# A change to a kernel

A Trainium2 kernel in raw Bass. Each change is traced through the code before it is run; then its result is given, and at the end why.

## The inputs

From the reference program:

~~~python
D_MODEL = 1024
BATCH = 1
SEQ = 1024
DEPTH = 1
CHUNK = 64
HEAD_DIM = 64
EPS = 1e-6
ROPE_THETA = 10000.0
A_HEADS = 4
A_LEFT_CHUNKS = 8
A_BAND = (A_LEFT_CHUNKS + 1) * CHUNK
REL_CLIP = 128
B_HEADS = 4
IDX_HEADS = 4
IDX_DIM = 64
TOPK_MAX = 256
Q_BLOCK = 128
C_WIDTH = 512
C_BLOCKS = 8
C_BLOCK_DIM = C_WIDTH // C_BLOCKS
C_CONV = 4
LRU_C = 8.0
N_BRANCH = 3
A_WIDTH = A_HEADS * HEAD_DIM
B_WIDTH = B_HEADS * HEAD_DIM
MIX_WIDTH = A_WIDTH + B_WIDTH + C_WIDTH
D_FF = -(-8 * D_MODEL // (3 * 256)) * 256
IN_SPLITS = (A_WIDTH, A_WIDTH, A_WIDTH,
             B_WIDTH, B_WIDTH, B_WIDTH,
             IDX_HEADS * IDX_DIM, IDX_DIM, IDX_HEADS,
             C_WIDTH, C_WIDTH,
             N_BRANCH * D_MODEL)
D_IN = sum(IN_SPLITS)
DEPTH_2 = 2
GRID_W = 64
CTX_LEN = 256
NEG = -1e30
ROPE_DIM = 64
A_HEADS_2 = 8
A_KV_HEADS = 2
A_HEAD_DIM = ROPE_DIM
A_WINDOW = 128
B_HEAD_DIM = ROPE_DIM
C_HEADS = 4
C_Q_RANK = 256
C_KV_RANK = 128
C_NOPE_DIM = 128
C_ROPE_DIM = ROPE_DIM
def setup_inputs(seed=0):
    out = dict(first_inputs(seed))
    for name, value in second_inputs(seed + 1).items():
        if name != "x":
            out[name + "_2"] = value
    return out
def setup_inputs(seed=0):
    import zlib
    import numpy as np
    out = dict(_drawn_inputs(seed))
    spreads = {}
    factors = {'g_mix': 4.74,
     'qk_gain_a': 8.0,
     'rel_bias': 8.0,
     'qk_gain_b': 8.0,
     'g_idx_k': 8.0,
     'conv_b': 2.806,
     'lru_ba': 8.0,
     'lru_bx': 8.0,
     'b_gate': 8.0,
     'g_ffn': 3.933,
     'ev_norm_g_2': 8.0,
     'ev_b_ada_2': 3.501,
     'ev_a_sink_2': 8.0,
     'ev_b_lambda_2': 8.0,
     'ev_b_subln_g_2': 8.0,
     'od_norm_g_2': 8.0,
     'od_b_ada_2': 5.267,
     'od_c_q_norm_g_2': 8.0,
     'od_c_kv_norm_g_2': 8.0,
     'od_d_rpb_2': 64.0,
     'final_norm_g_2': 9.018}
    for name, (base, spread) in spreads.items():
        noise = np.random.default_rng([zlib.crc32(name.encode()), seed]).standard_normal(out[name].shape)
        drawn = base * np.exp(spread * noise) if base else spread * noise
        out[name] = jnp.asarray(drawn.astype(out[name].dtype))
    for name, factor in factors.items():
        out[name] = (out[name] * factor).astype(out[name].dtype)
    return out
~~~

## The kernel

This version passes the check below. Parts that the changes do not touch are left out, as marked.

~~~python
import numpy as np
import concourse.bass as bass
from concourse import mybir
F = mybir.dt.float32
R = mybir.dt.float32r
ACT = mybir.ActivationFunctionType
ALU = mybir.AluOpType
AX = mybir.AxisListType
P = 128
T = 1024
TC = 1280
EPS = 1e-6
NEG = -1e30
# ... lines 14 to 24 stand in the diff
    tiles += [(f"{x}{m}", 8, 128) for x in ("ea", "oa") for m in range(24)]
    tiles += [("aq0", 8, 128), ("ak0", 8, 128)]
    pairs = ["a0", "a1", "b0", "b1"]
    for n, x in enumerate(pairs):
# ... lines 29 to 65 left out
    at, out = 0, {}
    for name, kt, m in weight_tiles():
# ... lines 68 to 77 left out
    at, out = 0, {}
# ... lines 79 to 92 left out
    def says(self, signal, key):
        signal.count += signal.by
        if signal.by == 1:
            self.n += 1
            who, n = self.name, self.n
            self.newest = (signal, key)
        else:
            who, n = signal, signal.count
        signal.table[key] = (signal.count, who, n, dict(self.seen))
        return signal.sem, signal.by
    def wait_ge(self, signal, key):
        if key not in signal.known:
            assert not self.e.real, key
            return
        count, who, n, past = signal.known[key]
        if self.seen.get(who, 0) >= n:
            return
        if self.e.real:
            self.e.engine.wait_ge(signal.sem, count)
        for x, m in past.items():
            if self.seen.get(x, 0) < m:
                self.seen[x] = m
        self.seen[who] = n
# ... lines 116 to 131 left out
        self.nc, self.at, self.n, self.marks = nc, (nc.sbuf_base + 63) // 64 * 64, 0, []
# ... lines 133 to 145 left out
        self.at = self.marks.pop()
    def over(self, at):
        self.marks.append(self.at)
        self.at = at
# ... lines 150 to 152 left out
        self.mem = mem
# ... lines 154 to 156 left out
        self.mem.at = self.mem.marks.pop()
class Step:
    def __init__(self, kind, **what):
        self.kind = kind
# ... lines 161 to 167 left out
MOVES, GATE_STORES, RING = 12, 4, 2
# ... lines 169 to 177 left out
        self.move = [Signal(nc, f"move{n}", 16) for n in range(MOVES)]
        self.gate_store = [Signal(nc, f"gate_store{n}", 16) for n in range(GATE_STORES)]
        self.raw = [Signal(nc, f"raw{n}", 16) for n in range(2)]
        self.ring = [Signal(nc, f"ring{n}", 16) for n in range(RING)]
# ... lines 182 to 188 left out
        self.nc, self.S, self.steps, self.n = nc, S, [], 0
        self.PS = nc.alloc_psum_tensor("PS", [P, 4096], F)
        self.bank_free = [[] for _ in range(8)]
# ... lines 192 to 195 left out
    def id(self):
        self.n += 1
        return self.n
    def add(self, kind, **what):
        self.steps.append(Step(kind, **what))
    def bank(self, b):
        return self.PS[:, 512 * b:512 * b + 512]
    def take(self, banks=None):
        if banks:
            b = banks[self.fill_turns % len(banks)]
            self.fill_turns += 1
        else:
            b = self.turns % 6
            self.turns += 1
        return b
    def move(self, out, in_, after=(), on="pool"):
        n = self.id()
        if on == "act":
            slot = self.gate_stores % GATE_STORES
            self.gate_stores += 1
            signal, before = self.S.gate_store[slot], self.gates_moved[slot]
            self.gates_moved[slot] = (signal, n)
        else:
            slot = self.moves % MOVES
            self.moves += 1
            signal, before = self.S.move[slot], self.moved[slot]
            self.moved[slot] = (signal, n)
        self.add("move", on=on, out=out, in_=in_, after=list(after), before=before, signal=signal, n=n)
        self.pending.append((signal, n))
        return (signal, n)
# ... lines 226 to 232 left out
        for _ in range(n):
# ... lines 234 to 238 left out
        for _ in self.jobs:
# ... lines 240 to 243 left out
        self.hi, self.lo, self.p0, self.p1, self.a = hi, lo, p0, p1, a
# ... lines 245 to 252 left out
class Attention:
    def __init__(self, p, mem, s_banks, pt_banks, o_banks, fill_banks, E, second=()):
        self.p, self.S = p, p.S
# ... lines 256 to 259 left out
        self.sums = [mem([P, 8]) for _ in self.E]
# ... lines 261 to 265 left out
    def use(self, E, free=()):
# ... lines 267 to 300 left out
        E, sums = self.E[e], self.sums[e]
# ... lines 302 to 312 left out
    def soft3(self, f):
        E = f["E"]
# ... lines 315 to 389 left out
        first, last, written = {}, {}, {}
# ... lines 391 to 405 left out
    def run(self, units, ready, fill=None, head=0, tail=None, rest=None):
# ... lines 407 to 478 left out
    def finish(self, late):
        u, f = late
        self.soft3(f)
        if f is u["fronts"][-1]:
            while self.todo:
                self.step()
            for part in u.get("parts", [u]):
                self.queue(part)
class Crossed:
    def __init__(self, p, mem, ring, o_banks, fill_banks, np=2):
        self.p, self.S, self.PS = p, p.S, p.PS
        self.ring, self.o_banks, self.fill_banks = ring, o_banks, fill_banks
        self.P = [mem([P, 2, 512]) for _ in range(np)]
# ... lines 492 to 494 left out
        self.U, self.L, self.G = (self.scratch[:, i, :] for i in range(3))
        self.p_free, self.h_free = [[] for _ in self.P], [[], []]
        self.u_free = []
        self.nr = self.nx = 0
# ... lines 499 to 511 left out
        r, at, free = self.next_ring()
# ... lines 513 to 524 left out
    def tops(self, mm, m, after, m_free, mw=None, mc=None, sinks=(), sink=None, p_=None, ph=None, pl=None):
        r, at, free = self.next_ring()
        n = self.p.id()
        S = self.S
        rows = mm.shape[1]
# ... lines 530 to 537 left out
        r, at, free = self.next_ring()
        n = self.p.id()
        passes = []
        for y, q0, w, c in segments:
# ... lines 542 to 549 left out
        for c, w, L, X in masks:
# ... lines 551 to 556 left out
        src = self.PS[:, at[0]:at[0] + 1024].rearrange("p (a c) -> p a c", a=2)[:, :, 0:w]
        P_, h_, l_ = self.P[i][:, :, 0:w], self.h[j][:, :, 0:w], self.l[j][:, :, 0:w]
        before = self.h_free[j]
# ... lines 560 to 568 left out
    def gather(self, x, q0, values, first, last, after, extra=None):
# ... lines 570 to 580 left out
        free = [t for b in self.o_banks for t in self.p.bank_free[b]] if first else []
        self.p.add("gather", x=x["n"], lead=lead, rest=rest, free=free, after=list(after))
        self.last_pv = (self.S.pv, ("x", x["n"]))
    def settle(self, w, gate=None, gate_there=(), y=None, y_free=(), then=None):
# ... lines 585 to 587 left out
        U, L, G = self.U[:, 0:w], self.L[:, 0:w], self.G[:, 0:w]
# ... lines 589 to 608 left out
    def run(self, chunks, keys, queries, ext, sm, values, after, v_after, fill=None, extra=None, settled=None, hook=None, end=None):
# ... lines 610 to 620 left out
        for q0, w, steps in chunks:
# ... lines 622 to 645 left out
def schedule(nc, S, w, vec_d, cst_d, tab_d, xT, ctxT, biasA, biasD, lruw, out):
    W_AT, _ = weight_offsets()
    V_AT, NVEC = offsets(VECS)
    C_AT, NCST = offsets(CONSTS)
    p = Plan(nc, S)
    mem = Memory(nc)
    PS, bank, bank_free, take, move = p.PS, p.bank, p.bank_free, p.take, p.move
    x1_d = nc.dram_tensor("x1_scratch", [8, P, T], F, kind="Internal").ap()
# ... lines 654 to 657 left out
    Hh = mem([P, 8, TC], R)
    Hl = mem([P, 8, TC], R)
    h_end = mem.at
    NRAW, NSPL = 2, 2
    raw = [mem([P, 1024]) for _ in range(NRAW)]
    whi = [mem([P, 1024], R) for _ in range(NSPL)]
    wlo = [mem([P, 1024], R) for _ in range(NSPL)]
# ... lines 665 to 667 left out
    tabs = mem([P, 2, T])
    small = mem([P, 49])
    rc, lam_t, nsink, epst = small[:, 0:32], small[:, 32:40], small[:, 40:48], small[:, 48:49]
    mods = {kind: (mem([P, 24, 2]), mem([P, 8, 2])) for kind in ("ev", "od")}
    csil = mem([P, 16])
    def vc(name, i=0, n=1):
        a = V_AT[name][0] + i
        return vec[:, a:a + n]
    def cc(name, r=P, n=None):
        a, m = C_AT[name]
        return cst[0:r, a:a + (n or m)]
    ident = cc("ident")
# ... lines 680 to 686 stand in the diff
        while st["load"] < min(upto, len(order)):
            i = st["load"]
            name, kt, m = order[i]
            s = i % NRAW
            at = W_AT[name][0]
            p.add("wload", i=i, out=raw[s][:, 0:kt * m], in_=w[at:at + P * kt * m].rearrange("(p c) -> p c", p=P),
                  signal=S.raw[s], free=raw_free[s])
            st["load"] += 1
    def w_prep(upto):
        while st["prep"] < min(upto, len(order)):
# ... lines 697 to 709 stand in the diff
        assert order[i][0] == name, (order[i], name)
        st["use"] += 1
        _, kt, m = order[i]
        w_load(i + NRAW)
        w_prep(i + ahead)
# ... lines 715 to 723 left out
    def linear_steps(name, rhs, chunks, evac, rows=P, banks=None, ahead=2, ks=None):
        get, kt, release, split_w = w_get(name, ahead)
        for n, (t0, tn) in enumerate(chunks):
            b = take(banks)
            o = bank(b)[0:rows, 0:tn]
            for i, k in enumerate(ks or range(kt)):
                X, after = rhs(k, t0, tn)
                p.add("lin", key=(name, t0), k=i, L=get(k), X=X, o=o, weights=split_w, free=bank_free[b] if i == 0 else [],
                      after=after, last=i == kt - 1)
                if i == kt - 1:
                    done = (S.lin, (name, t0))
                    bank_free[b] = evac(o, t0, tn, done)
                    if n == len(chunks) - 1:
                        release(done)
                yield
    def linear(*args, **kw):
        for _ in linear_steps(*args, **kw):
            pass
    def two_sets(jobs, first, then, side, **kw):
        for name, rhs, evac in jobs:
            linear(name, rhs, first + then, evac, **kw)
        finish(side)
    def finish(steps):
        for _ in steps:
            pass
# ... lines 749 to 755 left out
    def split_pair(jobs, first, side, marks):
        done = 0
        gens = [linear_steps(name, h_rhs, chunks, evac, ahead=2 - n) for n, (name, chunks, evac) in enumerate(jobs)]
# ... lines 759 to 771 left out
    h_ready = {}
    def h_rhs(k, t0, tn):
        return (Hh[:, k, t0:t0 + tn], Hl[:, k, t0:t0 + tn]), h_ready.get((k, t0), [])
    def split(hi, lo, src, after=()):
        n = p.id()
        p.add("split", n=n, hi=hi, lo=lo, src=src, after=list(after))
        return [(S.lo, n)]
    class Squares:
        def __init__(self, rs, sq):
            self.rs, self.sq = rs, sq
            self.free, self.n, self.t = [[] for _ in sq], 0, {}
            self.behind = None
        def add(self, c, x, tn, after=()):
            self.flush()
            r = self.rs[c][:, 0:tn]
            n = p.id()
            if c not in self.t:
                p.add("square", n=n, x=x, q=r, r=None, after=list(after))
                self.t[c] = [(S.square, n)]
                return
            i = self.n % len(self.sq)
            self.n += 1
            p.add("square", n=n, x=x, q=self.sq[i][:, 0:tn], r=None, after=list(after) + self.free[i])
            self.behind = n, c, i, r, self.sq[i][:, 0:tn]
        def flush(self):
            if self.behind:
                n, c, i, r, q = self.behind
                self.behind = None
                p.add("sumsq", n=n, q=q, r=r, before=self.t[c])
                self.t[c] = self.free[i] = [(S.sumsq, n)]
    def norm_bufs(ns, nr, nt, pieces=None):
# ... lines 803 to 805 left out
    def roots(b, tiles, after, width=1, eps=True, at_=None):
        s = rc_n[0] % 4
        rc_n[0] += at_ is None
        d = rc[:, 8 * s:8 * s + width * len(tiles)] if at_ is None else at_[:, 0:width * len(tiles)]
        n = p.id()
        o = bank(b)[:, 0:width * len(tiles)]
        p.add("cols", n=n, parts=[(o[:, width * y:width * y + width], terms) for y, terms in enumerate(tiles)],
              after=list(after), free=bank_free[b])
        p.add("root", n=n, rs=d, ps=o, eps=epst[:, 0:1] if eps else None, free=rc_free[s] if at_ is None else [])
        bank_free[b] = [(S.root, n)]
        return n, d, s, width, at_ is None
    def spread(b, of, y0, tn, m=P):
        n, d, s, width, shared = of
        parts = []
        for y in range(tn // 128):
            for x in range(width):
                i, w_ = width * (y0 + y) + x, m // width
                parts.append((bank(b)[w_ * x:w_ * x + w_, 128 * y:128 * y + 128], d[:, i:i + 1].to_broadcast([P, w_])))
        x = p.id()
        p.add("rows", n=x, parts=parts, after=(S.recip, n), free=bank_free[b])
        if shared:
            rc_free[s] = [(S.rows, x)]
        return bank(b)[0:m, 0:tn], (S.rows, x)
    def by_tiles(x, tn, X):
        return [[(x[:, 128 * y:128 * y + 128], X)] for y in range(tn // 128)]
    norm_n = [0]
    def norm_split(*args, **kw):
        out_events = {}
# ... lines 834 to 840 stand in the diff
            for c, (t0, tn) in enumerate(chunks):
                for k in range(kt):
                    sums.add(c, src(k, t0, tn), tn, ready(k))
        sums.flush()
        root_of, n = {}, 0
        chunks = [(c, t0, tn) for c, (t0, tn) in enumerate(chunks) if only is None or c in only]
        for c, t0, tn in chunks:
            root_of[c] = roots(take(), by_tiles(rs[c], tn, ones[:, 0:1]), sums.t[c])
        yield
        low = []
        def rest_of():
            m, key, how = low.pop(0)
# ... lines 853 to 859 stand in the diff
                i = n % len(tmp)
                sh = shift(k, c) if shift else None
                m = p.id()
                q, h = tmp[i][:, 0:tn], hi(k, t0, tn)
                p.add("normed", n=m, q=q, x=src(k, t0, tn), g=g(k, c), r=r, sh=sh, hi=h,
                      after=[root_t] + tmp_free[i] + ready(k))
                low.append((m, (k, t0), {"q": q, "hi": h, "lo": lo(k, t0, tn), "sh": sh, "i": i}))
                n += 1
                if len(low) > 1:
                    rest_of()
                if k == kt - 1:
                    rest_of()
                yield
            bank_free[b] = [(S.scale, m)]
    def copy_to(dst, scale=1.0, after=()):
        events = []
        def evac(o, t0, tn, done):
            n = p.id()
            p.add("copy", n=n, d=dst(t0, tn), o=o, scale=scale, after=[done] + (list(after) if not events else []))
            events.append((S.evac, n))
            return [(S.evac, n)]
        evac.events = events
        return evac
    def heads(n):
        a = C_AT["o64"][0]
        return cst[0:n, a:a + n].rearrange("p (a c) -> p a c", c=64)[:, :, 0]
    def post(items, bufs, between=None, after=()):
# ... lines 887 to 889 left out
        for w0 in range(0, len(work), deep):
# ... lines 891 to 896 left out
            normed = [c for c in batch if c["gain"] is not None]
# ... lines 898 to 900 left out
                c["of"] = roots(take(), by_tiles(c["x"], c["tn"], heads(c["rows"])), [(S.square, n)], c["rows"] // 64)
# ... lines 902 to 909 left out
            for c in batch:
                if c["swap"]:
                    b = take()
                    o = bank(b)[0:c["rows"], 0:c["tn"]]
                    cos, sin = (tabs[0:c["rows"], i, c["t0"]:c["t0"] + c["tn"]] for i in range(2))
# ... lines 915 to 933 left out
        for _ in token_major_steps(z, tiles, parts_, z_events, None, out_t):
# ... lines 935 to 948 left out
    def post_steps(items, bufs, banks, done):
        free = [[] for _ in bufs]
        work = [(it, t0, tn) for it in items for t0, tn in it[1]]
        for w0 in range(0, len(work), len(bufs)):
# ... lines 953 to 956 left out
            normed = [c for c in batch if c["gain"] is not None]
# ... lines 958 to 963 left out
                c["of"] = roots(take(banks), by_tiles(c["x"], c["tn"], heads(P)), [c["sq"]], 2)
# ... lines 965 to 973 left out
            for c in batch:
                if c["swap"]:
                    b = take(banks)
                    o = bank(b)[:, 0:c["tn"]]
                    cos, sin = (tabs[:, a, c["t0"]:c["t0"] + c["tn"]] for a in range(2))
# ... lines 979 to 987 left out
        for n, _ in enumerate(main):
# ... lines 989 to 992 left out
    def y_store(j, yt, n, after=()):
        return move(y_d[j][:, 0:n], yt[:, 0:n], after)
    with mem:
        mem([P, 7872])
        low_end = mem.at
        X = mem([P, 8, T])
        bufs = [norm_bufs(2, 1, 3) for _ in CH1]
        ld, blam = mem([P, 64]), mem([P, 256])
    t_c = [move(vec[:, :], vec_d[:, 0:NVEC]), move(cst[:, :], cst_d)]
    t_x = {(k, t0): move(X[:, k, t0:t0 + tn], xT[k][:, t0:t0 + tn]) for t0, tn in CH1 for k in range(8)}
    t_blam = move(blam[:, :], vec_d[:, NVEC:NVEC + 256])
# ... lines 1004 to 1019 stand in the diff
            z = [mem([P, T]) for _ in range(3)]
# ... lines 1021 to 1046 stand in the diff
            for b in range(2, 8):
                n = 128 * (b + 1)
                sc = score[b]
                for h in range(4):
# ... lines 1051 to 1055 left out
                    p.add("index", n=m, parts=[(PS[:, 512 * s0 + c0:512 * s0 + c0 + min(512, n - c0)],
                                                pair(iqh[h // 2], iql[h // 2], p0, p0 + 64, 128 * b, 128),
                                                pair(ikh, ikl, p0, p0 + 64, c0, min(512, n - c0)))
                                               for c0 in range(0, n, 512)],
                          ps=PS[:, 512 * s0:512 * s0 + n], relu=relu[nr % 2][:, 0:n], wi=wi[:, b, h:h + 1], sc=sc[:, :],
                          free=free, free_relu=r_free[nr % 2], h=h, b=b, edge=sc[0:64, n - 64:n])
                    for x_ in banks:
# ... lines 1063 to 1073 stand in the diff
                p.add("topk", b0=b0, score=score, m8=m8)
            p.add("nomask", score=score)
            st["lo"] = "pool"
            lw = mem([P, 4, 2, 128])
            t_l = move(lw[:, :, :, :], lruw)
            xc = [mem([P, T + 3]) for _ in range(4)]
# ... lines 1080 to 1109 stand in the diff
            def lru_scan(c):
                r = xc[c][:, 3:3 + T]
                for w_i, (dst, bn) in enumerate(((r, "lru_ba"), (i_, "lru_bx"))):
                    for t0, tn in CH1:
                        b = take()
                        n = p.id()
# ... lines 1116 to 1126 stand in the diff
                gd, gf, g_t = gate[x], g_free[x], []
                def ev_s(o, t0, tn, done):
                    n = p.id()
                    p.add("sigmoid", n=n, d=gd[:, t0:t0 + tn], o=o, bias=vc("b_gate", 8 * i + d),
# ... lines 1131 to 1141 stand in the diff
            st["lo"] = "dve"
            for kind in ("ev", "od"):
                b, (mod, gs) = m_bank[kind], mods[kind]
                o = PS[:, 512 * b:512 * b + 48].rearrange("p (a c) -> p a c", c=2)
                bb = vc(f"{kind}_b", 0, 24).rearrange("p (a c) -> p a c", c=1).to_broadcast([P, 24, 2])
# ... lines 1147 to 1150 left out
        with mem:
# ... lines 1152 to 1162 left out
            with mem.over(e_at):
                bufs = [mem([P, 512]) for _ in range(8)]
# ... lines 1165 to 1174 left out
            def qk_job(s, z, kind, j, banks):
                e_ = copy_to(lambda t0, tn: z[:, t0:t0 + tn])
# ... lines 1177 to 1185 left out
            for n_ab, (kind, j) in enumerate(order_ab):
# ... lines 1187 to 1191 left out
                def value_steps(banks):
                    e_ = copy_to(lambda t0, tn: zv[:, t0:t0 + tn], after=t_y)
# ... lines 1194 to 1249 left out
        t_tab = move(tabs[:, :, :], tab_d[1].rearrange("a p t -> p a t"))
# ... lines 1251 to 1281 left out
    h_ready = {}
    with mem:
        X = mem([P, 8, TC])
# ... lines 1285 to 1287 left out
        bufs = norm_bufs(1, 3, 4, [mem([P, 512]) for _ in range(6)] + sg)
        t_x = load_x(X, xT, True)
        def add_to(d, sums=None):
# ... lines 1291 to 1307 left out
            return norm_steps(h_ready, x_at, 8, cc("o1024"), CH1, lambda k, c: vc("g_ffn", k), None, no_wait, hh_at, hl_at,
                              bufs, sums, [c])
# ... lines 1310 to 1313 left out
            return norm_steps(h_ready, x_at, 8, cc("o1024"), CH2, lambda k, c: g_[:, k, cond_of(c):cond_of(c) + 1],
                              lambda k, c: m_[:, k, cond_of(c):cond_of(c) + 1], no_wait, hh_at, hl_at, bufs, sums, only)
        sums = Squares(bufs[1], bufs[0])
# ... lines 1317 to 1373 left out
        mod, gs = mods["ev"]
# ... lines 1375 to 1377 left out
        for on in ("act", "dve", "pool"):
            p.add("ready", on=on, after=events)
    with mem:
        at = Crossed(p, mem, [(0, 1), (2, 3)], (4, 5), [6, 7])
# ... lines 1382 to 1395 left out
        def z_linear(name, z, scale=1.0, banks=None):
# ... lines 1397 to 1416 left out
        for n, _ in enumerate(steps):
# ... lines 1418 to 1469 left out
        chunks = [(q0, w, [(seg, masked(seg)) for seg in steps]) for q0, w, steps in window_steps]
# ... lines 1471 to 1518 left out
            def end():
                if j < 3:
                    q_t[:] = split(qh[:, :], ql[:, :], zq[:, :], q_done + [at.last_cross])
# ... lines 1522 to 1541 left out
        ev = {}
# ... lines 1543 to 1580 left out
        for _ in next_steps(CHE, {"k": "fk0"}, None):
            pass
        for _ in weave(next_steps(CHE, {"v": "fv0"}, None), rotate_steps("k", done), 2):
            pass
        done += fq_events
        ready = parts_of("qk", done)
# ... lines 1587 to 1676 left out
    with mem:
        X = mem([P, 8, TC])
        mem([P, 8192])
        spare = [mem([P, 512]) for _ in range(2)]
        bufs = norm_bufs(1, 3, 4, [mem([P, 512]) for _ in range(6)] + spare)
        t_x = load_x(X, x1_d, True)
        def add_gated(d, sums=None):
# ... lines 1684 to 1690 left out
        h_ready = {}
        sums = Squares(bufs[1], bufs[0])
# ... lines 1693 to 1695 left out
        mod, gs = mods["od"]
# ... lines 1697 to 1701 left out
        at = Attention(p, mem, [[0, 1], [2, 3]], [4, 5], [6], [7], [mem([P, T]) for _ in range(4)] + [tabs[:, i, :] for i in range(2)])
# ... lines 1703 to 1727 left out
        ready = parts_of("qk", ev["q"] + ev["k"])
# ... lines 1729 to 1772 left out
    t_tab = move(tabs[:, :, :], tab_d[1].rearrange("a p t -> p a t"))
# ... lines 1774 to 1938 left out
    with mem.over(h_at):
        mem([P, TC])
        late = [(mem([P, T], R), mem([P, T], R)) for _ in range(4)]
        X = mem([P, 8, T])
        t_x = load_x(X, x1_d, False)
# ... lines 1944 to 1952 left out
        sums = Squares(rs, sq)
# ... lines 1954 to 1956 left out
            of = roots(take(), by_tiles(rs[c], tn, cc("o1024")[:, 0:1]), sums.t[c])
# ... lines 1958 to 1969 left out
    pe.e.engine.matmul(o, L[0], X[0], start=start, stop=False)
# ... lines 1971 to 2124 left out
def scalar_program(act, p):
    S, e = p.S, act.e.engine
    for s in p.steps:
# ... lines 2128 to 2154 left out
        elif s.kind == "square":
            for ev in s["after"]:
                act.wait_ge(*ev)
            e.activation(s["q"], s["x"], ACT.Square).then_inc(*act.says(S.square, n))
        elif s.kind == "root":
            act.wait_ge(S.mean, n)
# ... lines 2161 to 2163 left out
        elif s.kind == "normed":
            act.wait_ge(S.scale, n)
# ... lines 2166 to 2169 left out
        elif s.kind == "copy":
# ... lines 2171 to 2174 left out
            else:
                e.mul(s["d"], s["o"], s["scale"]).then_inc(*act.says(S.evac, n))
# ... lines 2177 to 2193 left out
        elif s.kind == "lambda":
            act.wait_ge(S.lru, ("lambda", 1))
            e.activation(s["lam"][:, 4:6], s["lam"][:, 2:4], ACT.Exp).then_inc(*act.says(S.lruact, "lambda"))
# ... lines 2197 to 2201 left out
        elif s.kind == "cond":
            e.activation(s["csil"], s["cond"], ACT.Silu).then_inc(*act.says(S.gateact, "cond"))
        elif s.kind == "decay":
            act.wait_ge(S.lru, "abs")
            e.activation(s["sb"], s["sb"], ACT.Exp, scale=-1.0).then_inc(*act.says(S.lruact, "decay"))
        elif s.kind == "conv":
            c = s["c"]
# ... lines 2209 to 2218 stand in the diff
            act.wait_ge(*s["gates"])
            e.activation(s["a"], s["r"], ACT.Exp, scale=s["c8"]).then_inc(*act.says(S.lruact, ("a", c)))
            e.activation(s["th"], s["r"], ACT.Tanh, scale=s["nc8"]).then_inc(*act.says(S.lruact, ("th", c)))
            act.wait_ge(S.lru, ("r", c))
            e.activation(s["r"], s["r"], ACT.Sqrt).then_inc(*act.says(S.lruact, ("root", c)))
        elif s.kind == "soft2":
            f = s["f"]
            sums, scale, n, two = f["sums"], f.get("scale", 1.0), f["n"], len(f["softs"]) - 1
# ... lines 2227 to 2237 left out
        elif s.kind == "turn":
# ... lines 2239 to 2241 left out
            e.copy(s["h"], s["src"]).then_inc(*act.says(S.hi, ("pt", s["u"], s["g"])))
# ... lines 2243 to 2255 left out
        elif s.kind == "tops":
# ... lines 2257 to 2260 left out
            if s["sink"] is not None:
                act.wait_ge(S.evac, (n, "m"))
                e.activation(s["p"], s["m"].bitcast(F), ACT.Exp, bias=s["sink"]).then_inc(*act.says(S.exp, (n, "sink")))
                act.wait_ge(S.exp, (n, "sink"))
                e.copy(s["ph"], s["p"]).then_inc(*act.says(S.hi, (n, "sink")))
        elif s.kind == "cross":
# ... lines 2267 to 2270 left out
            e.activation(s["p"], s["src"], ACT.Exp).then_inc(*act.says(S.exp, ("x", n)))
# ... lines 2272 to 2291 left out
def vector_program(dve, p):
    S, e = p.S, dve.e.engine
    for s in p.steps:
# ... lines 2295 to 2404 left out
        elif s.kind == "decay":
            lam, sa, sb, sc, sd = s["lam"], s["sa"], s["sb"], s["sc"], s["sd"]
            e.tensor_scalar(sa, lam, -1.0, None, ALU.mult).then_inc(*dve.says(S.lru, "minus"))
            dve.wait_ge(S.lru, "minus")
            e.tensor_tensor(sb, sa, lam, ALU.max).then_inc(*dve.says(S.lru, "abs"))
# ... lines 2410 to 2412 left out
            e.reciprocal(sc, sc).then_inc(*dve.says(S.lru, "d1"))
            dve.wait_ge(S.lru, "d1")
            e.tensor_tensor(sb, sb, sc, ALU.mult).then_inc(*dve.says(S.lru, "d2"))
            dve.wait_ge(S.lru, "d2")
# ... lines 2417 to 2431 left out
            e.tensor_scalar(s["c8"], sd, -8.0, None, ALU.mult)
            e.tensor_scalar(s["nc8"], sd, 8.0, None, ALU.mult).then_inc(*dve.says(S.lru, "decay"))
        elif s.kind == "conv":
# ... lines 2435 to 2451 stand in the diff
            e.scalar_tensor_tensor(out=r, in0=r, scalar=1.0, in1=s["th"], op0=ALU.add,
                                   op1=ALU.mult).then_inc(*dve.says(S.lru, ("r", c)))
            dve.wait_ge(S.lruact, ("root", c))
            e.tensor_tensor(i, i, r, ALU.mult).then_inc(*dve.says(S.lru, ("in", c)))
            dve.wait_ge(S.lru, ("in", c))
            e.tensor_tensor_scan(s["th"], s["a"], i, 0.0, ALU.mult, ALU.add).then_inc(*dve.says(S.lru, ("scan", c)))
# ... lines 2458 to 2461 left out
            e.tensor_tensor(s["yc"], s["th"], s["gl"], ALU.mult).then_inc(*dve.says(S.lru, ("y", c)))
        elif s.kind == "mods":
            kind = s["of"]
            dve.wait_ge(S.mod, (kind, 23))
            e.tensor_tensor(s["mod"], s["o"], s["b"], ALU.add).then_inc(*dve.says(S.lru, ("mods", kind)))
# ... lines 2467 to 2470 left out
        elif s.kind == "gain":
            e.tensor_scalar(s["out"], s["g"], 0.125, None, ALU.mult).then_inc(*dve.says(S.scale, ("gain", s["of"])))
        elif s.kind == "gain8":
            e.tensor_scalar(s["out"], s["g"], 1.0 - (0.8 - 0.6), None, ALU.mult).then_inc(*dve.says(S.scale, "gain8"))
# ... lines 2475 to 2488 left out
        elif s.kind == "merge":
# ... lines 2490 to 2496 left out
            else:
                if s["i"] == 2:
                    dve.wait_ge(S.merge, ((key[0], key[1], 1), "sum"))
                e.tensor_tensor(s["t"], s["o"], s["gate"], ALU.mult).then_inc(*dve.says(S.merge, (key, "x")))
                dve.wait_ge(S.merge, (key, "x"))
                e.tensor_tensor(s["mg"], s["mg"], s["t"], ALU.add).then_inc(*dve.says(S.merge, (key, "sum")))
# ... lines 2503 to 2891 left out
def kernel(**inputs):
# ... lines 2893 to 2897 left out
    for name, a in arrays.items():
        feed[f"in_{name}"] = np.ascontiguousarray(a)
        args.append(nc.dram_tensor(f"in_{name}", a.shape, F, kind="ExternalInput").ap())
# ... lines 2901 to 2905 left out
~~~

## The check

Each version is built for the chip and then run in the instruction-level simulator with its race detector on. The run must end, and the outputs must be finite and agree with the reference within bounds. A version can fail by a data race, a semaphore race, a deadlock, NaN or inf, wrong values, a read of memory that it has not written, or a refusal by the build. The simulator fills memory that was never written with NaN and refuses most reads of bytes that still belong to an earlier tile. The race detector takes semaphore waits and drains, with what follows from them, as order. Queue order serves between TensorE's matmuls and transposes, except in the row-tile case below; on another engine it does not order a compute instruction's write after an earlier compute instruction's read, whatever the distance. It also counts as data races, when nothing orders them, two engines on one PSUM bank and 32-partition quadrant, reads included; two matmuls from different row tiles of one tiling mode into one bank and quadrant; and two Pool instructions in which different Q7 cores both read or both write the same 16 partitions, the cores being counted from each operand's start partition. A wait on an engine's compute instruction covers its earlier compute instructions. Most reads of SBUF or PSUM bytes last written under another tensor's name are refused, padding included.

## Change 1, to the kernel above

~~~diff
--- before.py
+++ after.py
@@ -14,11 +14,11 @@
 OUT_OF_RANGE = -3.0e38
 TAKEN = -3.3e38
 FFN_GROUPS = [3, 3, 4, 4, 4, 4]
-LRU_AT = [15, 17, 19, 21]
+LRU_AT = [17, 18, 20, 21]
 CH1 = [(0, 512), (512, 512)]
 CH2 = [(0, 512), (512, 512), (1024, 256)]
 def weight_tiles():
-    tiles = [("iq0", 8, 128), ("iq1", 8, 128), ("ikw", 8, 68)]
+    tiles = [("ikw", 8, 68), ("iq0", 8, 128), ("iq1", 8, 128)]
     for j in range(4):
         tiles += [(f"cx{j}", 8, 128), (f"cy{j}", 8, 128)]
     tiles += [(f"gt{i}_{d}", 8, 128) for d in range(8) for i in range(3)]
@@ -680,7 +680,7 @@
     p.ident, p.nsink, p.lam_t, p.vc = ident, nsink, lam_t, vc
     order = [x for x in weight_tiles() if x[0][:2] not in ("ea", "oa")]
     raw_free = [[] for _ in range(NRAW)]
-    spl_free = [[] for _ in range(NSPL)]
+    spl_free = [[] for _ in range(NSPL + 1)]
     st = {"load": 0, "prep": 0, "use": 0, "spl": 0, "lo": "dve"}
     parts = {}
     def w_load(upto):
@@ -697,13 +697,13 @@
             i = st["prep"]
             name, kt, m = order[i]
             if name[:2] != "oa":
-                s, c, r = st["spl"] % NSPL, kt * m, i % NRAW
+                s, c, r = 2 if i == 2 else st["spl"] % NSPL, kt * m, i % NRAW
                 lo_on = S.lo if st["lo"] == "dve" else S.lo_g
                 p.add("wprep", i=i, on=st["lo"], hi=whi[s][:, 0:c], lo=wlo[s][:, 0:c], src=raw[r][:, 0:c],
                       raw=S.raw[r], free=spl_free[s])
                 raw_free[r] = [(lo_on, ("w", i))]
                 parts[i] = (s, (lo_on, ("w", i)))
-                st["spl"] += 1
+                st["spl"] += i != 2
             st["prep"] += 1
     def w_get(name, ahead=2):
         i = st["use"]
@@ -834,7 +834,7 @@
         for _ in norm_steps(out_events, *args, **kw):
             pass
         return out_events
-    def norm_steps(out_events, src, kt, ones, chunks, g, shift, ready, hi, lo, bufs, sums=None, only=None):
+    def norm_steps(out_events, src, kt, ones, chunks, g, shift, ready, hi, lo, bufs, sums=None, only=None, own=None):
         sq, rs, tmp, tmp_free = bufs
         if sums is None:
             sums = Squares(rs, sq)
@@ -853,7 +853,7 @@
             p.add("normlo", n=m, **how)
             tmp_free[how["i"]] = out_events[key] = [(S.lo, m)]
         for c, t0, tn in chunks:
-            b = 6 + norm_n[0] % 2
+            b = own() if own else 6 + norm_n[0] % 2
             norm_n[0] += 1
             r, root_t = spread(b, root_of[c], 0, tn)
             for k in range(kt):
@@ -1004,16 +1004,50 @@
     t_tab = move(tabs[:, :, :], tab_d[0].rearrange("a p t -> p a t"))
     p.add("begin", eps=epst[:, :], after=t_c)
     w_load(NRAW)
-    for c, (t0, tn) in enumerate(CH1):
-        h_ready.update(norm_split(
-            lambda k, t0, tn: X[:, k, t0:t0 + tn], 8, cc("o1024"), [(t0, tn)], lambda k, _: vc("g_mix", k), None,
-            lambda k: [t_x[k, t0]], lambda k, t0, tn: Hh[:, k, t0:t0 + tn], lambda k, t0, tn: Hl[:, k, t0:t0 + tn],
-            bufs[c]))
-    p.add("ready", on="dve", after=[t_tab])
-    p.add("ready", on="pool", after=[t_tab])
-    p.add("lambda", blam=[blam[:, 64 * i:64 * i + 64] for i in range(4)], ld=ld[:, :], lam=lam_t, after=t_blam,
-          sink=vc("sink", 0, 8), nsink=nsink[:, :])
-    lambda_done = (S.lru, "lambda")
+    with mem:
+        whi.append(mem([P, 1024], R))
+        wlo.append(mem([P, 1024], R))
+        ring = [mem([P, T]) for _ in range(RING)]
+    m_bank = {"ev": 6, "od": 7}
+    m_all = [(kind, m_) for kind in ("ev", "od") for m_ in range(24)]
+    m_next, m_fetched = [0], [0]
+    def m_fetch(upto, after=()):
+        while m_fetched[0] < min(upto, 48):
+            n = m_fetched[0]
+            kind, m_ = m_all[n]
+            at_ = W_AT[f"{kind[0]}a{m_}"][0]
+            p.add("eload", n=n, out=ring[n % RING][:, :], in_=w[at_:at_ + P * 1024].rearrange("(p c) -> p c", p=P),
+                  signal=S.ring[n % RING], free=list(after) + [(S.mod, m_all[n - RING])] * (n >= RING))
+            m_fetched[0] += 1
+    def modulate(last=False):
+        n = m_next[0]
+        m_next[0] += 1
+        kind, m_ = m_all[n]
+        at_ = 512 * m_bank[kind] + 2 * m_
+        p.add("mod", of=kind, m=m_, L=[ring[n % RING][:, 128 * k:128 * k + 128] for k in range(8)],
+              o=PS[:, at_:at_ + 2], csil=csil, after=(S.ring[n % RING], ("ea", n)))
+        if not last:
+            m_fetch(n + 1 + RING)
+    def first_norm(c, sums=None):
+        return norm_steps(
+            h_ready, lambda k, t0, tn: X[:, k, t0:t0 + tn], 8, cc("o1024"), CH1, lambda k, _: vc("g_mix", k), None,
+            lambda k: [t_x[k, CH1[c][0]]], lambda k, t0, tn: Hh[:, k, t0:t0 + tn], lambda k, t0, tn: Hl[:, k, t0:t0 + tn],
+            (bufs[c][0], {c: bufs[c][1][0]}, bufs[c][2], bufs[c][3]), sums, [c], take)
+    def first_sums(c):
+        t0, tn = CH1[c]
+        sums = Squares({c: bufs[c][1][0]}, bufs[c][0])
+        for k in range(8):
+            sums.add(c, X[:, k, t0:t0 + tn], tn, [t_x[k, t0]])
+        sums.flush()
+        return sums
+    w_prep(2)
+    p.add("cond", csil=csil[:, :], cond=vc("cond", 0, 16))
+    first = first_norm(0, first_sums(0))
+    next(first)
+    w_load(3)
+    w_prep(3)
+    m_fetch(RING, [t_x[7, 0]])
+    finish(first)
     with mem:
         score = [mem([P, 128 * (b + 1)]) for b in range(8)]
         with mem:
@@ -1021,26 +1055,113 @@
             assert mem.at <= low_end
             iqh, iql = [mem([P, T], R) for _ in range(2)], [mem([P, T], R) for _ in range(2)]
             ikh, ikl = mem([P, T], R), mem([P, T], R)
-            tmp = [mem([P, 512]) for _ in range(4)]
+            tmp = [mem([P, 512]) for _ in range(8)]
             relu = [mem([P, T]) for _ in range(2)]
             wi = mem([P, 8, 4])
-            ev = []
-            for j, name in enumerate(("iq0", "iq1", "ikw")):
-                r = P if j < 2 else 68
-                e_ = copy_to(lambda t0, tn, j=j, r=r: z[j][0:r, t0:t0 + tn])
-                linear(name, h_rhs, CH1, e_, rows=r)
+            late_ring = [mem([P, T]) for _ in range(RING)]
+            late_end = mem.at
+            gens, ev = [], []
+            for j, (name, r) in enumerate((("ikw", 68), ("iq0", P), ("iq1", P))):
+                e_ = copy_to(lambda t0, tn, j=j, r=r: z[(2, 0, 1)[j]][0:r, t0:t0 + tn])
+                gens.append(linear_steps(name, h_rhs, CH1, e_, rows=r, ahead=3 - j))
                 ev.append(e_.events)
-            p.add("ready", on="act", after=[lambda_done])
-            p.add("ready", on="pool", after=[lambda_done])
+            ik, q0, q1 = gens
+            def steps_of(g, n):
+                for _ in range(n):
+                    next(g)
+            late_sums = first_sums(1)
+            second = first_norm(1, late_sums)
+            for _ in range(3):
+                steps_of(ik, 2)
+                modulate()
+            steps_of(ik, 2)
+            steps_of(q0, 8)
+            next(second)
+            steps_of(q1, 4)
+            finish(second)
+            normed = [t for k in range(8) for t in h_ready[k, 512]]
+            steps_of(q1, 4)
+            p.add("ready", on="dve", after=[t_tab])
+            p.add("ready", on="pool", after=[t_tab] + normed)
+            p.add("ready", on="act", after=normed)
+            items = {"k": (z[2], 64, vc("ik_g"), ikh, ikl, ev[0]), "q0": (z[0], P, None, iqh[0], iql[0], ev[1]),
+                     "q1": (z[1], P, None, iqh[1], iql[1], ev[2])}
+            pairs_free, where, t_of, qk_t = [[] for _ in range(4)], {}, {}, []
+            def buffers(name, c):
+                if (name, c) not in where:
+                    where[name, c] = len(where) % 4
+                i = where[name, c]
+                rows_ = items[name][1]
+                return tmp[2 * i][0:rows_, :], tmp[2 * i + 1][0:rows_, :], i
+            def key_mean(c):
+                x, _, i = buffers("k", c)
+                t0, tn = CH1[c]
+                n = p.id()
+                p.add("square", n=n, x=z[2][0:64, t0:t0 + tn], q=x, r=None, after=ev[0][c:c + 1] + pairs_free[i])
+                t_of["mean", c] = roots(take(), by_tiles(x, tn, heads(64)), [(S.square, n)])
+            def key_scaled(c):
+                t0, tn = CH1[c]
+                b = take()
+                r, t = spread(b, t_of["mean", c], 0, tn, 64)
+                n = p.id()
+                p.add("scale", n=n, z=z[2][0:64, t0:t0 + tn], g=vc("ik_g")[0:64, :], r=r, after=[t])
+                bank_free[b] = t_of["k", c] = [(S.scale, n)]
+            def begin(name, c):
+                zz, rows_, _, _, _, events = items[name]
+                x, y, i = buffers(name, c)
+                t0, tn = CH1[c]
+                b = take()
+                cos, sin = (tabs[0:rows_, a, t0:t0 + tn] for a in range(2))
+                n = t_of["rot", name, c] = p.id()
+                p.add("rotate", n=n, o=bank(b)[0:rows_, 0:tn], swap=cc("swap32", rows_, rows_), z=zz[0:rows_, t0:t0 + tn],
+                      cos=cos, sin=sin, x=x, y=y, after=t_of.get((name, c), events[c:c + 1]), free=bank_free[b],
+                      free_x=pairs_free[i])
+                bank_free[b] = [(S.rot, ("sin", n))]
+            def end(name, c):
+                zz, rows_, _, hi, lo, _ = items[name]
+                x, y, i = buffers(name, c)
+                t0, tn = CH1[c]
+                n = t_of["rot", name, c]
+                p.add("rotated", n=n, z=zz[0:rows_, t0:t0 + tn], x=x, y=y)
+                pairs_free[i] = [(S.rot, ("sum", n))]
+                t = split(hi[0:rows_, t0:t0 + tn], lo[0:rows_, t0:t0 + tn], zz[0:rows_, t0:t0 + tn], pairs_free[i])
+                qk_t.extend(t)
+                return t
+            finish(ik)
+            w_prep(4)
+            begin("q0", 0)
+            begin("q1", 0)
+            key_mean(0)
+            key_mean(1)
+            finish(q0)
+            w_prep(5)
+            end("q0", 0)
+            end("q1", 0)
+            key_scaled(0)
+            key_scaled(1)
+            steps_of(q1, 4)
+            begin("k", 0)
+            begin("k", 1)
+            begin("q0", 1)
+            finish(q1)
+            modulate()
+            k_t = end("k", 0) + end("k", 1)
+            d1 = move(ikh[64:128, :], ikh[0:64, :], k_t)
+            d2 = move(ikl[64:128, :], ikl[0:64, :], k_t)
+            begin("q1", 1)
+            modulate()
+            modulate()
+            end("q0", 1)
+            modulate(last=True)
+            end("q1", 1)
+            modulate(last=True)
+            ring = late_ring
+            m_fetch(m_next[0] + RING, normed + [(S.mod, m_all[m_next[0] - 1])])
             b = take()
             o = PS[:, 512 * b:512 * b + 32].rearrange("p (a c) -> p a c", c=4)
             p.add("wi", blocks=[z[2][64:68, 128 * i:128 * i + 128] for i in range(8)], out=512 * b, o=o,
-                  ident=ident[64:68, 64:68], wi=wi[:, :, :], after=ev[2] + [lambda_done], free=bank_free[b])
+                  ident=ident[64:68, 64:68], wi=wi[:, :, :], after=ev[0], free=bank_free[b])
             bank_free[b] = [(S.score, "wi")]
-            qk_t = post([(z[2], 64, CH1, vc("ik_g"), "swap32", ikh, ikl, ev[2])]
-                        + [(z[j], P, CH1, None, "swap32", iqh[j], iql[j], ev[j]) for j in range(2)], tmp)
-            d1 = move(ikh[64:128, :], ikh[0:64, :], qk_t)
-            d2 = move(ikl[64:128, :], ikl[0:64, :], qk_t)
             p.add("ready", on="pe", after=qk_t + [d1, d2])
             r_free = [[], []]
             nr = 0
@@ -1063,11 +1184,14 @@
                         bank_free[x_] = [(S.evac, m)]
                     r_free[nr % 2] = [(S.score, (b, h))]
                     nr += 1
+                    if nr % 3 == 0:
+                        modulate(nr > 18)
+            p.add("lambda", blam=[blam[:, 64 * i:64 * i + 64] for i in range(4)], ld=ld[:, :], lam=lam_t, after=t_blam,
+                  sink=vc("sink", 0, 8), nsink=nsink[:, :])
             p.fence()
         with mem:
             m8 = [mem([P, 8]) for _ in range(2)]
             c8, nc8, sa, sb_, sc_, sd_ = (mem([P, 4]) for _ in range(6))
-            p.add("cond", csil=csil[:, :], cond=vc("cond", 0, 16))
             p.add("decay", lam=vc("lam", 0, 4), c8=c8[:, :], nc8=nc8[:, :], sa=sa[:, :], sb=sb_[:, :], sc=sc_[:, :],
                   sd=sd_[:, :])
             for b0 in (2, 4, 6):
@@ -1080,30 +1204,19 @@
             gl = [mem([P, T]) for _ in range(4)]
             gate = [mem([P, T]) for _ in range(2)]
             p.add("xpad", xc=[xc[c][:, 0:3] for c in range(4)])
+            u, i_, a_, th = (mem([P, T]) for _ in range(4))
+            ring = [mem([P, T]) for _ in range(RING)]
+            m_fetch(m_next[0] + RING, [(S.mod, m_all[m_next[0] - 1])])
             xc_t, gl_t = [], []
             for c in range(4):
                 e1 = copy_to(lambda t0, tn: xc[c][:, 3 + t0:3 + t0 + tn])
                 linear(f"cx{c}", h_rhs, CH1, e1)
                 xc_t.append(e1.events + [(S.pad, "xc")])
+                modulate()
                 e1 = copy_to(lambda t0, tn: gl[c][:, t0:t0 + tn])
                 linear(f"cy{c}", h_rhs, CH1, e1)
                 gl_t.append(e1.events)
-            u, i_, a_, th = (mem([P, T]) for _ in range(4))
-            ring = [mem([P, T]) for _ in range(RING)]
-            m_bank = {"ev": 6, "od": 7}
-            m_all = [(kind, m_) for kind in ("ev", "od") for m_ in range(24)]
-            def m_fetch(n):
-                kind, m_ = m_all[n]
-                at_ = W_AT[f"{kind[0]}a{m_}"][0]
-                p.add("eload", n=n, out=ring[n % RING][:, :], in_=w[at_:at_ + P * 1024].rearrange("(p c) -> p c", p=P),
-                      signal=S.ring[n % RING], free=[(S.mod, m_all[n - RING])] if n >= RING else [])
-            def modulate(n):
-                kind, m_ = m_all[n]
-                at_ = 512 * m_bank[kind] + 2 * m_
-                p.add("mod", of=kind, m=m_, L=[ring[n % RING][:, 128 * k:128 * k + 128] for k in range(8)],
-                      o=PS[:, at_:at_ + 2], csil=csil, after=(S.ring[n % RING], ("ea", n)))
-                if n + RING < 48:
-                    m_fetch(n + RING)
+                modulate()
             def lru_conv(c):
                 p.add("conv", c=c, gl=gl[c][:, :], gl_done=gl_t[c], u=u[:, :], x=[xc[c][:, j:j + T] for j in range(4)],
                       w=[vc("conv_w", 4 * j + c) for j in range(4)], b=vc("conv_b", c), x_done=xc_t[c])
@@ -1116,11 +1229,12 @@
                         p.add("lrugate", n=n, c=c, o=bank(b), L=lw[:, c, w_i, :], X=u[:, t0:t0 + tn], d=dst[:, t0:t0 + tn],
                               bias=vc(bn, c), after=t_l, free=bank_free[b])
                         bank_free[b] = [(S.evac, n)]
+                p.add("scan1", c=c, gates=(S.evac, n), i=i_[:, :], u=u[:, :])
+                if c < 3:
+                    lru_conv(c + 1)
                 p.add("scan", c=c, gates=(S.evac, n), a=a_[:, :], r=r, th=th[:, :], i=i_[:, :], u=u[:, :], yc=gl[c][:, :],
                       gl=gl[c][:, :], c8=c8[:, c:c + 1], nc8=nc8[:, c:c + 1], free=[])
                 y_store(4 + c, gl[c], T, [(S.lru, ("y", c))])
-            for n in range(RING):
-                m_fetch(n)
             g_free = [[], []]
             for n_g in range(24):
                 d, i, x = n_g // 3, n_g % 3, n_g % 2
@@ -1131,11 +1245,11 @@
                           after=[done] + gf)
                     g_t.append((S.evac, n))
                     return [(S.evac, n)]
-                if n_g in LRU_AT:
-                    lru_conv(LRU_AT.index(n_g))
+                if n_g == LRU_AT[0]:
+                    lru_conv(0)
                 for n, _ in enumerate(linear_steps(f"gt{i}_{d}", h_rhs, CH1, ev_s)):
-                    if n % 8 == 3:
-                        modulate(2 * n_g + n // 8)
+                    if n == 7:
+                        modulate()
                 g_free[x] = [move(g_d[8 * i + d], gd[:, :], g_t, on="act")]
                 if n_g in LRU_AT:
                     lru_scan(LRU_AT.index(n_g))
@@ -2209,10 +2323,10 @@
             for ev in s["gl_done"]:
                 act.wait_ge(*ev)
             e.activation(s["gl"], s["gl"], ACT.Gelu_apprx_tanh).then_inc(*act.says(S.gateact, ("gelu", c)))
-            if c:
-                act.wait_ge(S.lru, ("y", c - 1))
         elif s.kind == "lrugate":
             act.wait_ge(S.lrum, n)
+            if s["c"]:
+                act.wait_ge(S.lru, ("y", s["c"] - 1))
             e.activation(s["d"], s["o"], ACT.Sigmoid, bias=s["bias"]).then_inc(*act.says(S.evac, n))
         elif s.kind == "scan":
             c = s["c"]
@@ -2435,17 +2549,16 @@
             c = s["c"]
             for ev in s["x_done"]:
                 dve.wait_ge(*ev)
-            if c:
-                dve.wait_ge(S.lru, ("y", c - 1))
             e.tensor_scalar(s["u"], s["x"][0], s["w"][0], s["b"], ALU.mult, ALU.add).then_inc(*dve.says(S.lru, ("u", c, 0)))
             for j in range(1, 4):
                 dve.wait_ge(S.lru, ("u", c, j - 1))
                 e.scalar_tensor_tensor(out=s["u"], in0=s["x"][j], scalar=s["w"][j], in1=s["u"], op0=ALU.mult,
                                        op1=ALU.add).then_inc(*dve.says(S.lru, ("u", c, j)))
+        elif s.kind == "scan1":
+            dve.wait_ge(*s["gates"])
+            e.tensor_tensor(s["i"], s["i"], s["u"], ALU.mult).then_inc(*dve.says(S.lru, ("iu", s["c"])))
         elif s.kind == "scan":
             c, r, i = s["c"], s["r"], s["i"]
-            dve.wait_ge(*s["gates"])
-            e.tensor_tensor(i, i, s["u"], ALU.mult).then_inc(*dve.says(S.lru, ("iu", c)))
             dve.wait_ge(S.lruact, ("th", c))
             e.tensor_tensor(r, s["a"], s["a"], ALU.mult).then_inc(*dve.says(S.lru, ("aa", c)))
             dve.wait_ge(S.lru, ("aa", c))
~~~

### Trace

1. The diff, hunk by hunk.
- `LRU_AT` becomes 17, 18, 20, 21, and `ikw` moves first in `weight_tiles`.
- `spl_free` gains a third slot; weight 2 (`iq1`) uses `whi[2]`/`wlo[2]`, and `st["spl"]` skips it.
- `norm_steps` takes `own` for its PSUM bank.
- The start of the kernel gets `whi[2]`, `wlo[2]`, an early `ring`, `m_fetch`, `modulate`, `cond`, `first_norm` and `first_sums`.
- The index section gets 8 `tmp` tiles, `late_ring`, interleaved linears and hand-unrolled rotation, in place of `post`.
- Each third head gets a `modulate`; `lambda` moves to the end of that block.
- The lru section gets a third `ring` and modulates among `cx`/`cy`; a new step `scan1` is followed by `lru_conv(c + 1)` before `scan`.
- On ScalarE the wait on `("y", c - 1)` moves from `conv` to `lrugate`.
- On VectorE the wait on `("y", c - 1)` leaves `conv`, and `i*u` moves from `scan` to `scan1`.

2. Weight slots. Does weight 2 disturb the alternation? Weights 0 and 1 take slots 0 and 1, weight 2 takes slot 2, and weight 3 takes `st["spl"] % 2` = 0, whose `spl_free[0]` is released by `ikw`. `finish(ik)` stands before `w_prep(4)`, and `finish(q0)` before `w_prep(5)`, so each release is recorded first. Raw slots are 0, 1, 0, with `w_load(3)` after `w_prep(2)` set `raw_free[0]`. Closed.

3. Modulate counts. Do fetches and uses agree?
- Early ring: `m_fetch(2)`, then n = 0 fetches up to 3, and n = 5 up to 8; n = 6 and 7 carry `last=True`. The calls are 3, 1, 2, 1, 1 = 8.
- Late ring: fetched up to 10, n = 8..13 fetch up to 16. With 6 blocks of 4 heads, `nr` reaches 24, giving 8 calls; `nr` = 21 and 24 are last.
- Third ring: fetched up to 18; 8 calls in `cx`/`cy` reach 24, and 24 calls at `n == 7` reach 48. `min(upto, 48)` stops the fetch.
All 48 are used once, each after its own load. Each ring change passes the preceding `mod` as `free`. Closed.

4. PSUM. Banks 6 and 7 hold the running mods from the start. Does the first norm still write there? It passes `own=take`, and `take()` gives `self.turns % 6`, so banks 0 to 5; `roots` uses `take()` too. The previous `6 + norm_n % 2` is avoided. Closed.

5. Space reuse. The early `whi[2]`, `wlo[2]` and rings take 4 + 4 + 8 = 16 KiB from the base, under `score`, which takes 4·128·36 = 18432 bytes. Scores are written only after index matmuls, which TensorE issues after the `iq1` matmuls and the early mods. `z` ends at 18432 + 12288 = 30720, below 7872·4 = 31488, so `z` does not touch `X`. The query and key tiles run over `X` to about 55296, and `tmp` (16 KiB) to about 71680, over the end of `X` (64256) and part of `bufs[0]`. `relu` and `late_ring` reach about 88200, over `bufs[1]`.
Does the second half's norm still read there? ScalarE and Pool get `ready` with `normed`; `late_ring` loads take `normed` as `free`. VectorE has no such wait, but its read of `X` for a tile signals the scale that the high-part copy and then the low part follow; the exact lines are left out. Nothing printed shows a fault.

6. ScalarE at the lru. Does `lrugate` of c + 1 overwrite `r` or `i_` early? It does `act.wait_ge(S.lru, ("y", s["c"] - 1))` before its sigmoid, and y(c) is VectorE's last listed instruction of `scan` c, so `i_` and `th` are past use. Closed. The gelu before it touches only `gl[c]` of its own c. Closed.

7. VectorE at the lru. `u` is a single tile: `u, i_, a_, th = (mem([P, T]) for _ in range(4))`. First trip, from `n_g` = 17: `lru_conv(0)` fills `u`; `lru_scan(0)` adds four `lrugate`, then `scan1` 0, `lru_conv(1)`, `scan` 0. VectorE runs the steps in this order:
- `dve.wait_ge(*s["gates"])`
- `e.tensor_tensor(s["i"], s["i"], s["u"], ALU.mult)`, signalling `("iu", 0)`
- the waits of `x_done` for c = 1
- `e.tensor_scalar(s["u"], s["x"][0], ...)`, writing all of `u`.

8. Is TensorE's read of `u` for gates 0 over before that write? The gate wait is on the last sigmoid, which waited `S.lrum` of the last matmul; a wait covers earlier ones. That side closes.

9. Is VectorE's own read of `u` in `scan1` over before the write? Nothing waits on `("iu", 0)` between the two. The remaining waits are `xc_t[1]`: two copies made by the linear of `cx1` and the pad, all issued long before gate 17. Their completion cannot imply that a later multiply has finished, whether or not `wait_ge` emits them. No drain is printed in either branch. Before the change the convolution of c came behind the whole of `scan` c - 1, where VectorE's own wait on `("aa", c - 1)` already covered the earlier `i*u`; putting `lru_conv(c + 1)` between `scan1` and `scan` is what loses that order. The check says that queue order off TensorE does not order a write after an earlier read. The Trainium skill's VectorE page agrees in spirit: the pipeline drain between vector ops is a start gap, not a visibility fence.

10. Middle and last trips: c = 1 writes `u` for conv 2 and c = 2 for conv 3 in the same way; c = 3 skips `lru_conv`. So the unordered pair occurs three times, over all 128 partitions and 4096 bytes. The values would likely be right, as the write streams behind the read, but the detector judges order.

11. Weighing. The weight slots, rings, banks and gate waits close. What is left is a write of `u` by VectorE's convolution after `scan1`'s read of `u`, without any wait in between, on every schedule. The forecast is a data race reported on `u`, at the first `scan1`/conv pair.

Verdict before the run: it fails with a data race (chance of passing: 7 in 100).

### Result

The version deadlocked.

~~~text
DeadlockException: Deadlock detected!
simulate(): machine quiescent with 67 timeline(s) still parked — deadlock:
  core 0 I-20567: parked on SemWait { wait: SyncWait { sync_type: semaphore, id: 159, ant_name: Some("raw0"), wait_mode: sem_ge_imm, wait_value: Some(48), wait_reg: None }, receive_overhead_ns: 8 }
  core 0 I-24695: parked on SemWait { wait: SyncWait { sync_type: semaphore, id: 116, ant_name: Some("hi"), wait_mode: sem_ge_imm, wait_value: Some(21), wait_reg: None }, receive_overhead_ns: 7 }
[cut]
~~~

## Trying a fix

The order is `ikw`, `iq0`, `iq1`, `cx0`, `cy0`. `raw0` takes weights 0, 2 and 4 at 16 each, so the wait for 48 is the preparation of `cy0`. The wait for `hi` 21 is likely its low part. The message is cut. `iq1` asks only for `w_load(4)`, so the new `w_prep(5)` prepares weight 4 unloaded. The later `w_load(5)` from `cx0` then takes `raw_free[0]`, already set to `("w", 4)`: load and preparation wait for each other. The load must be recorded before its preparation, which keeps the early preparation. `w_prep(4)` is sound: load 3 precedes it. Apart from this, step 9's race on `u` remains: the convolution needs a wait on `("iu", c - 1)`, which is narrower than the removed wait.

~~~diff
--- before.py
+++ after.py
@@ -1135,4 +1135,5 @@
             key_mean(1)
             finish(q0)
+            w_load(5)
             w_prep(5)
             end("q0", 0)
@@ -2550,4 +2551,6 @@
             for ev in s["x_done"]:
                 dve.wait_ge(*ev)
+            if c:
+                dve.wait_ge(S.lru, ("iu", c - 1))
             e.tensor_scalar(s["u"], s["x"][0], s["w"][0], s["b"], ALU.mult, ALU.add).then_inc(*dve.says(S.lru, ("u", c, 0)))
             for j in range(1, 4):
~~~

`w_load(5)` now waits for `("w", 2)`, recorded long before, and the calls from `cx0` find weight 4 loaded and prepared. Slot 1 was released by `finish(q0)`. The wait on `("iu", c - 1)` names an earlier VectorE instruction, so it cannot deadlock, and it orders the rewrite of `u`. No tile is added. The remaining risk is a race that the deadlock hid, chiefly in the reused space of `X` and `bufs`, where left-out lines decide. Chance of passing: 72 in 100.

The patched version passed the check.

The run confirms that with both hunks no wait stays parked and no race is reported; the patched version was not run on a chip. The patch cures the deadlock and keeps the early preparation of weights 3 and 4. The wait on `("iu", c - 1)` was not tested alone, so the race that the cause calls remaining was never shown by a run.

## Why change 1 failed

The rule comes from the code: a load must be planned before the preparation that reads it, because `w_load` takes whatever release `raw_free[s]` holds at that moment. In the printed lines, before the change, only `w_get` prepared weights, calling `w_load(i + NRAW)` ahead of `w_prep(i + ahead)`, with `ahead` at most `NRAW`. The cycle is built of semaphore waits, so a chip would hang too; the lines that emit the load's wait are left out, and the cut message shows only the waits for `raw0` and `hi`.

The trace in hindsight. Step 2 went wrong. It quoted `w_prep(4)` and `w_prep(5)` but tested only the releases of the split slots, and its raw slots "are 0, 1, 0" stop at weight 2. It took for granted that a load precedes every preparation, although the bare calls pass by `w_get`. Counting `st["load"]`, which stands at 4, against `w_prep(5)` would have shown the fault.

The race of steps 7 to 10 is a separate matter. The deadlocked run does not settle it, and no run had the load mended and the wait absent. By the check's rule the pair is unordered without a wait, and the patched version supplies one on `("iu", c - 1)`. Step 11 repeats step 2's error when it says that the weight slots close, and so it forecast the race, although the weight cycle lies far earlier in the plan.

To carry over. When a change calls the prepare step of a load ring directly, outside the routine that loads first, or lets it look further ahead than the loads, count the loads planned against the preparations planned, and check which event the late load would take as its slot's release.
